# A change to a kernel

A Trainium2 kernel in Tile. Each change is traced through the code before it is run; then its result is given, and at the end why.

## The inputs

From the reference program:

~~~python
D_MODEL = 2048
BATCH = 1
SEQ = 256
DEPTH = 1
D_MIX = D_MODEL
MLSTM_WIDTH = D_MIX // 2
MLSTM_HEADS = 4
MLSTM_HEAD_DIM = MLSTM_WIDTH // MLSTM_HEADS
MLSTM_CHUNK = 128
CONV_WIDTH = 4
S5_WIDTH = D_MIX - MLSTM_WIDTH
S5_GROUP = 16
S5_GROUPS = S5_WIDTH // S5_GROUP
S5_STATE = 64
S5_DT_MIN = 1e-3
S5_DT_MAX = 1e-1
PEER_HEADS = 8
PEER_NKEYS = 128
PEER_EXPERTS = PEER_NKEYS * PEER_NKEYS
PEER_TOPK = 16
PEER_QDIM = 256
PEER_BLOCK = 128
RMS_EPS = 1e-6
N_IN = 4 * MLSTM_WIDTH + 2 * MLSTM_HEADS + S5_WIDTH
HEAD_DIM = 128
SB_HEADS = 6
SB_BLOCK = 128
DIL_GROUPS = ((128, 1), (512, 4), (2048, 16))
DIL_HEADS_PER_GROUP = 2
DIL_HEADS = DIL_HEADS_PER_GROUP * len(DIL_GROUPS)
GLA_HEADS = 4
GLA_DK = 128
GLA_DV = 256
GLA_GATE_RANK = 16
GLA_GATE_TAU = 16.0
GLA_CHUNK = 64
N_BRANCH = 3
D_FF = -(-8 * D_MODEL // (3 * 256)) * 256
N_MOD = 6
EPS = 1e-6
SB_W = SB_HEADS * HEAD_DIM
DIL_W = DIL_HEADS * HEAD_DIM
DIL_OUT_W = DIL_HEADS_PER_GROUP * HEAD_DIM
def setup_inputs(seed=0):
    out = dict(first_inputs(seed))
    for name, value in second_inputs(seed + 1).items():
        if name != "x":
            out[name + "_2"] = value
    return out
def setup_inputs(seed=0):
    import zlib
    import numpy as np
    out = dict(_drawn_inputs(seed))
    spreads = {}
    factors = {'s5_lambda_re': 47.088,
     'norm1_gain_2': 8.0,
     'norm2_gain_2': 8.0,
     'sb_q_gain_2': 34.215,
     'sb_k_gain_2': 30.419,
     'dil_q_gain_2': 8.0,
     'dil_k_gain_2': 8.0,
     'b_gla_a_2': 8.0,
     'gla_out_gain_2': 8.0}
    for name, (base, spread) in spreads.items():
        noise = np.random.default_rng([zlib.crc32(name.encode()), seed]).standard_normal(out[name].shape)
        drawn = base * np.exp(spread * noise) if base else spread * noise
        out[name] = __import__('jax').numpy.asarray(drawn.astype(out[name].dtype))
    for name, factor in factors.items():
        out[name] = (out[name] * factor).astype(out[name].dtype)
    return out
~~~

## The kernel

This version passes the check below. Parts that the changes do not touch are left out, as marked.

~~~python
import math
from contextlib import ExitStack, contextmanager
import numpy as np
import concourse.bass as bass
import concourse.bacc as bacc
import concourse.tile as tile
from concourse import mybir
from concourse.bass_utils import run_bass_kernel_spmd
F32 = mybir.dt.float32
F32R = mybir.dt.float32r
BF16 = mybir.dt.bfloat16
I32 = mybir.dt.int32
U32 = mybir.dt.uint32
U8 = mybir.dt.uint8
AF = mybir.ActivationFunctionType
OP = mybir.AluOpType
AX = mybir.AxisListType
PSUM = bass.MemoryType.PSUM
DRAM = bass.MemoryType.DRAM
D = 2048
T = 256
KD = D // 128
EPS = 1e-6
NEG = -1e30
RC = 1024
MW = 1024
S5G, S5P, S5H = 64, 64, 16
W_IN_TILES = [512, 256, 264] + [512] * 8
W2_TILES = [272, 256] + [512] * 3 + [512] * 3 + [512, 256] + [512] * 3 + [512, 256] + [512] * 2
FT = 44
def pack(w, widths):
    k = w.shape[0]
    out, o = [], 0
    for n in widths:
        out.append(w[:, o:o + n].reshape(k // 128, 128, n).transpose(1, 0, 2).ravel())
        o += n
    assert o == w.shape[1]
    return np.concatenate(out)
def cols(v):
    v = np.asarray(v)
    return np.ascontiguousarray(v.reshape(-1, 128).T)
def rows(v):
    v = np.asarray(v).reshape(1, -1)
    return np.ascontiguousarray(np.broadcast_to(v, (128, v.shape[1])))
def layout(inp):
    a = {k: np.asarray(v) for k, v in inp.items()}
    o = {}
    o["x"] = a["x"][0]
    g1, w = a["norm1_g"][0], a["w_in"][0]
    q, k, v, og, gt, u = np.split(w, [MW, 2 * MW, 3 * MW, 4 * MW, 4 * MW + 8], axis=1)
    w2 = np.concatenate([u, gt, q[:, :512], k[:, :512], v[:, :512], og[:, :512],
                         q[:, 512:], k[:, 512:], v[:, 512:], og[:, 512:]], axis=1)
    o["w_in"] = pack(w2, W_IN_TILES)
# ... lines 54 to 75 left out
    o["peer_u"] = pack(a["peer_u"][0].reshape(128, 128, D).transpose(2, 1, 0).reshape(D, -1), [512] * 32)
# ... lines 77 to 84 left out
    gates = gates.reshape(D, 3, 4, 512)
# ... lines 86 to 88 left out
    wf = a["w_ffn_in_2"][0].reshape(D, 2, 22, 256).transpose(0, 2, 1, 3).reshape(D, -1)
# ... lines 90 to 92 left out
    o["vecs2"] = np.concatenate([cols(a["norm1_gain_2"][0]), cols(a["norm2_gain_2"][0]), cols(a["b_ada_2"][0])] + hg,
# ... lines 94 to 97 left out
class Kern:
    def __init__(self, tc, A, ctx):
        self.tc, self.nc, self.A, self.ctx = tc, tc.nc, A, ctx
        self.side = [[], []]
    def pool(self, name, bufs=1, space=None):
        return self.ctx.enter_context(self.tc.tile_pool(name=name, bufs=bufs, space=space) if space is not None
                                      else self.tc.tile_pool(name=name, bufs=bufs))
    def dump(self, name, ap):
        if name in self.A:
            self.nc.sync.dma_start(self.A[name], ap)
    def add_side(self, gen, q=0):
        self.side[q].append(gen)
    def step(self, n=1):
        for q in self.side:
            for _ in range(n):
# ... lines 113 to 118 left out
    def drain(self):
        while any(self.side):
            self.step()
    def setup(self):
# ... lines 123 to 144 left out
        nc.sync.dma_start(self.vecs, self.A["vecs"])
# ... lines 146 to 148 left out
    def stream(self, raws, sc, splits):
        old = getattr(self, "st", None), getattr(self, "stp", None)
        with self.tc.tile_pool(name="stream", bufs=1) as st:
# ... lines 152 to 154 left out
    def raw(self, src, n):
        r = self.st.tile([128, RC], F32, name="raw", bufs=self.stp[0])
        self.nc.sync.dma_start(r[:, :n], src)
        return r
    def split(self, r, n):
        nc = self.nc
        _, sc, bufs = self.stp
# ... lines 162 to 166 left out
    def gemm(self, wname, widths, KT, xh, xl, cb, steps=1, base=0):
        nc, w = self.nc, self.A[wname]
        off = base
        sc = self.stp[1]
        for i, wn in enumerate(widths):
            P = [self.psG.tile([128, 512], F32, name="g") for _ in range(2)]
            per = RC // wn
            sub = max(1, sc // wn)
            for k0 in range(0, KT, per):
# ... lines 176 to 178 left out
                for j0 in range(0, kn, sub):
                    jn = min(sub, kn - j0)
                    h, l = self.split(r[:, j0 * wn:(j0 + jn) * wn], jn * wn)
                    for j in range(jn):
                        k = k0 + j0 + j
                        hs, ls = h[:, j * wn:(j + 1) * wn], l[:, j * wn:(j + 1) * wn]
                        for tb in range(2):
                            t = slice(tb * 128, tb * 128 + 128)
                            o = P[tb][:, :wn]
                            nc.tensor.matmul(o, xl[:, k, t], hs, start=k == 0, stop=False)
                            nc.tensor.matmul(o, xh[:, k, t], hs, start=False, stop=False)
                            nc.tensor.matmul(o, xh[:, k, t], ls, start=False, stop=k == KT - 1)
# ... lines 191 to 195 left out
        V = self.nc.vector
# ... lines 197 to 203 left out
        V.tensor_tensor(t, r, r, op=OP.mult)
        V.tensor_tensor(t, t, v, op=OP.mult)
        V.tensor_scalar(t, t, -0.5, 1.5, op0=OP.mult, op1=OP.add)
        V.tensor_tensor(r, r, t, op=OP.mult)
        return r
    def transpose4(self, src_aps):
        p = self.bank()
        for i, s in enumerate(src_aps):
            self.nc.tensor.transpose(p[:, i * 128:(i + 1) * 128], s, self.ident)
        return p
    def norm_T(self, X, xh, xl, work, gain, shift=None):
        nc = self.nc
        for tb in range(2):
            sq = work.tile([128, D], F32, name="nsq", bufs=1)
            ss = work.tile([128, 1], F32, name="nss", bufs=2)
            nc.scalar.activation(sq, X[tb], AF.Square, accum_out=ss)
            r = self.rstd(work, ss, D)
            nc.vector.tensor_scalar(sq, X[tb], r, None, op0=OP.mult)
            t = slice(tb * 128, tb * 128 + 128)
            for q in range(4):
                p = self.transpose4([sq[:, (4 * q + i) * 128:(4 * q + i + 1) * 128] for i in range(4)])
                for i in range(4):
                    k = 4 * q + i
                    pi = p[:, i * 128:(i + 1) * 128]
                    g = gain[:, k:k + 1]
                    if shift is None:
                        nc.scalar.activation(xh[:, k, t], pi, AF.Copy, scale=g)
                        nc.vector.scalar_tensor_tensor(xl[:, k, t], pi, g, xh[:, k, t].bitcast(F32),
                                                       op0=OP.mult, op1=OP.subtract)
                    else:
                        s = shift[:, k:k + 1]
                        v = work.tile([128, 128], F32, name="nv", bufs=2)
                        nc.vector.tensor_scalar(v, pi, g, s, op0=OP.mult, op1=OP.add)
                        nc.scalar.activation(xh[:, k, t], v, AF.Copy)
                        nc.vector.tensor_tensor(xl[:, k, t], v, xh[:, k, t].bitcast(F32), op=OP.subtract)
    def s5_params(self, p):
        nc = self.nc
        prm = p.tile([128, 96 + 2048], F32, name="s5prm")
        nc.sync.dma_start(prm, self.A["s5p"])
        lre, lim, ldt = (prm[:, i * 32:(i + 1) * 32] for i in range(3))
        br, bi, cr, ci = (prm[:, 96 + i * 512:96 + (i + 1) * 512].rearrange("p (m h) -> p m h", m=32) for i in range(4))
# ... lines 245 to 248 left out
        V = nc.vector
        dt, mag, th = sm(), sm(), sm()
        nc.scalar.activation(dt, ldt, AF.Exp)
        V.tensor_tensor(mag, lre, dt, op=OP.mult)
        V.tensor_tensor(th, lim, dt, op=OP.mult)
# ... lines 254 to 257 left out
        V.tensor_scalar(k, k, MAGIC, None, op0=OP.subtract)
# ... lines 259 to 274 left out
        V.tensor_tensor(ar, mag, cs, op=OP.mult)
        V.tensor_tensor(ai, mag, sn, op=OP.mult)
        den, t1, t2, fr, fi, am = sm(), sm(), sm(), sm(), sm(), sm()
        V.tensor_tensor(den, lre, lre, op=OP.mult)
        V.tensor_tensor(t1, lim, lim, op=OP.mult)
        V.tensor_tensor(den, den, t1, op=OP.add)
        V.reciprocal(den, den)
        V.tensor_scalar(am, ar, 1.0, None, op0=OP.subtract)
        yield
        V.tensor_tensor(t1, am, lre, op=OP.mult)
        V.tensor_tensor(t2, ai, lim, op=OP.mult)
        V.tensor_tensor(t1, t1, t2, op=OP.add)
        V.tensor_tensor(fr, t1, den, op=OP.mult)
        V.tensor_tensor(t1, ai, lre, op=OP.mult)
        V.tensor_tensor(t2, am, lim, op=OP.mult)
        V.tensor_tensor(t1, t1, t2, op=OP.subtract)
        V.tensor_tensor(fi, t1, den, op=OP.mult)
# ... lines 292 to 310 left out
        V.tensor_copy(cpad[:, 0, :, :16], cr)
        V.tensor_scalar(cpad[:, 1, :, :16], ci, -1.0, None, op0=OP.mult)
        yield
        self.s5 = dict(pw=pw, fr=fr, fi=fi, br=br, bi=bi, cr=cr, ci=ci, cpad=cpad)
# ... lines 315 to 320 left out
    def s5_half(self, p, s, uT=None):
        nc, V, q5 = self.nc, self.nc.vector, self.s5
        pw = q5["pw"]
        ms = slice(16 * s, 16 * s + 16)
# ... lines 325 to 327 left out
        def cmul(dst_r, dst_i, xr, xi, yr, yi):
            bc = lambda z: z[:, :, None].to_broadcast([128, 16, 16])
# ... lines 330 to 345 left out
        for hf in range(2):
            pr = slice(hf * 64, hf * 64 + 64)
            b = self.bank()
            for n4 in range(4):
                for gr in range(4):
                    m = (4 * s + n4) * 4 + gr
                    o = b[gr * 32:gr * 32 + 32, n4 * 128:(n4 + 1) * 128]
                    for r in range(2):
                        nc.tensor.matmul(o, cpad[pr, r, m, :], GB[pr, r, m - 16 * s].rearrange("p j h -> p (j h)"),
                                         start=r == 0, stop=r == 1, skip_group_check=True,
                                         tile_position=(hf * 64, gr * 32))
# ... lines 357 to 361 left out
            q = hf * 2 + s
            dr = p.tile([128, 16, 16], F32, name="s5dr", bufs=1)
            nc.gpsimd.dma_start(dr.rearrange("p g o -> p (g o)"), self.A["s5d"][:, q * 256:(q + 1) * 256])
            V.tensor_tensor(dr, dr, self.dm[:, None, :].to_broadcast([128, 16, 16]), op=OP.mult)
# ... lines 366 to 380 left out
        for q in (2 * s, 2 * s + 1):
            b = self.bank()
            bv = b.rearrange("p (mq r hf x) -> p mq r hf x", mq=2, r=2, hf=2)
            for mq2 in range(2):
# ... lines 385 to 391 left out
                for hf in range(2):
                    for gr in range(4):
                        g = hf * 32 + mq * 4 + gr
                        nc.tensor.matmul(bv[gr * 32:gr * 32 + 32, mq2, :, hf, :], U[:, g, :],
                                         gt[:, gr, :, hf * 64:hf * 64 + 64], start=True, stop=True,
# ... lines 397 to 407 left out
    def s5_main(self, p, ys):
        nc, V = self.nc, self.nc.vector
        U, Vt = self.U, self.Vt
        pw, cr, ci = self.s5["pw"], self.s5["cr"], self.s5["ci"]
        E = nc.gpsimd
        G2s = {}
        def make_g2(s):
            ms = slice(16 * s, 16 * s + 16)
# ... lines 416 to 418 left out
            bc = lambda z: z[:, ms, None].to_broadcast([128, 16, 16])
            for i in range(8):
                xr, xi = pw[:, i, 0], pw[:, i, 1]
                E.tensor_tensor(tA, bc(xr), cr[:, ms], op=OP.mult)
# ... lines 423 to 425 left out
                E.tensor_tensor(tB, bc(xi), cr[:, ms], op=OP.mult)
# ... lines 427 to 441 left out
        for s in range(2):
# ... lines 443 to 445 left out
            for hf in range(2):
                q = hf * 2 + s
# ... lines 448 to 453 left out
                for n4 in range(4):
                    mq = s * 4 + n4
                    for gr in range(4):
                        g = hf * 32 + mq * 4 + gr
# ... lines 458 to 460 left out
                pr = slice(hf * 64, hf * 64 + 64)
                for n4 in range(4):
                    for gr in range(4):
                        m = (s * 4 + n4) * 4 + gr
                        o = b[gr * 32:gr * 32 + 32, n4 * 128:(n4 + 1) * 128]
                        for r in range(2):
                            nc.tensor.matmul(o, S[pr, :, r, m], G2[pr, r, m - 16 * s].rearrange("p i o -> p (i o)"),
                                             start=False, stop=r == 1, skip_group_check=True,
                                             tile_position=(hf * 64, gr * 32))
                h4 = hf * 8 + s * 4
# ... lines 471 to 485 left out
        nc.gpsimd.dma_start(glu.rearrange("p a b c -> p (a b c)"), self.A["glu"])
# ... lines 487 to 496 left out
    def mlstm_gates(self, p, gt):
        nc, V = self.nc, self.nc.vector
# ... lines 499 to 504 left out
        V.tensor_scalar(lf, x, 0.0, None, op0=OP.min)
        V.tensor_tensor(lf, lf, e, op=OP.subtract)
# ... lines 507 to 516 left out
        for c in range(2):
            pt = self.transpose4([r[:, c, h:h + 1].to_broadcast([128, 128]) for h in range(4)])
            rr = p.tile([128, 512], F32, name=f"mg_row{c}")
            nc.scalar.activation(rr, pt, AF.Copy)
            self.rrow.append(rr)
# ... lines 522 to 524 left out
        V.tensor_scalar(mu, mu, 0.0, None, op0=OP.max)
# ... lines 526 to 532 left out
        V.tensor_scalar(cm, self.jp, 0.0, NEG, op0=OP.is_gt, op1=OP.mult)
        self.cm = cm
        yield
    def mlstm_head(self, p, h, qT, kT, V1, hm):
        nc, V = self.nc, self.nc.vector
# ... lines 538 to 549 left out
        for c in range(2):
            t = slice(c * 128, c * 128 + 128)
# ... lines 552 to 597 left out
    def phase_a(self):
        nc, V, A = self.nc, self.nc.vector, self.A
        with ExitStack() as ex:
            xh = self.act.tile([128, KD, T], F32R, name="xh")
            xl = self.act.tile([128, KD, T], F32R, name="xl")
            with self.tc.tile_pool(name="pa0", bufs=1) as p0:
                X = []
                for tb in range(2):
                    x = p0.tile([128, D], F32, name=f"X{tb}")
                    nc.sync.dma_start(x, A["x"][tb * 128:(tb + 1) * 128, :])
                    X.append(x)
                self.norm_T(X, xh, xl, p0, self.vecs[:, 0:16])
            s5 = ex.enter_context(self.tc.tile_pool(name="s5", bufs=1))
# ... lines 611 to 615 left out
            nc.sync.dma_start(bg, A["b_gates"])
            self.add_side(self.s5_params(s5))
# ... lines 618 to 628 left out
            off = self.gemm("w_in", W_IN_TILES[:3], KD, xh, xl, cb_u, steps=1)
            self.dump("d_uT", uT.rearrange("p g j c -> p (g j c)"))
            self.add_side(self.s5_half(s5, 0, uT))
            self.add_side(self.s5_half(s5, 1))
            self.add_side(self.s5_main(s5, ys))
            self.add_side(self.mlstm_gates(mp, gt), 1)
# ... lines 635 to 638 left out
            def cb(i, P):
                half, kind = divmod(i, 4)
                if kind == 3:
# ... lines 642 to 644 left out
                    return self.add_side(fin(half, og), 1)
                if kind == 2:
# ... lines 647 to 650 left out
                    for h in range(2):
                        self.add_side(self.mlstm_head(mp, half * 2 + h, cur[0], cur[1], V1, hm), 1)
# ... lines 653 to 673 left out
            self.gemm("w_in", W_IN_TILES[3:], KD, xh, xl, cb, steps=2, base=off)
            self.drain()
            self.dump("d_ys", ys.rearrange("p a b -> p (a b)"))
            self.dump("d_hm", hm[1])
            mix_h = self.act.tile([128, KD, T], F32R, name="xh")
            mix_l = self.act.tile([128, KD, T], F32R, name="xl")
            nc.scalar.activation(mix_h[:, 8:16], ys, AF.Copy)
            V.tensor_tensor(mix_l[:, 8:16], ys, mix_h[:, 8:16].bitcast(F32), op=OP.subtract)
            for q in range(2):
                for tb in range(2):
                    z = hm[tb][:, q * 512:(q + 1) * 512]
                    b = self.transpose4([z[:, n * 128:(n + 1) * 128] for n in range(4)])
                    t = slice(tb * 128, tb * 128 + 128)
                    for n in range(4):
                        k = q * 4 + n
                        g = self.vecs[:, 48 + k:49 + k]
                        bn = b[:, n * 128:(n + 1) * 128]
                        nc.scalar.activation(mix_h[:, k, t], bn, AF.Copy, scale=g)
                        V.scalar_tensor_tensor(mix_l[:, k, t], bn, g, mix_h[:, k, t].bitcast(F32),
                                               op0=OP.mult, op1=OP.subtract)
        return mix_h, mix_l
    def mixer_out(self, X, mix_h, mix_l):
        nc, V, A = self.nc, self.nc.vector, self.A
        for tb in range(2):
            nc.sync.dma_start(X[tb], A["x"][tb * 128:(tb + 1) * 128, :])
        def cb_out(i, P):
            for tb in range(2):
                xs = X[tb][:, i * 512:(i + 1) * 512]
                V.tensor_tensor(xs, xs, P[tb], op=OP.add)
# ... lines 703 to 709 stand in the diff
        nc.scalar.activation(cr, cr, AF.Silu)
        w = self.A["w_ada"]
        for j in range(j0, j1):
            nb, hf = divmod(j, 2)
# ... lines 714 to 720 stand in the diff
        nc.sync.dma_start(sk.rearrange("p a b -> p (a b)"), A["subk"])
        v16, i16 = self.v16, self.i16
        def topk(sc, tb, hp):
            v, ix = v16[:, tb, hp], i16[:, tb, hp]
            V.max(v[:, 0:8], sc)
            V.max_index(ix[:, 0:8], v[:, 0:8], sc)
            s2 = p.tile([128, 128], F32, name="sc2", bufs=2)
            V.match_replace(s2, v[:, 0:8], sc, -3.0e38)
            V.max(v[:, 8:16], s2)
            V.max_index(ix[:, 8:16], v[:, 8:16], s2)
        def tops(i, tb, sc):
            for n in range(4):
                topk(sc[:, n * 128:(n + 1) * 128], tb, i * 4 + n)
                yield
        def cb(i, P):
            for tb in range(2):
                s = p.tile([128, 512], F32, name="pev", bufs=2)
                nc.scalar.activation(s, P[tb], AF.Copy)
                b = self.transpose4([s[:, n * 128:(n + 1) * 128] for n in range(4)])
                qt = p.tile([128, 512], F32, name="pqt", bufs=2)
# ... lines 741 to 747 left out
                self.add_side(tops(i, tb, sc))
        self.gemm("wq", [512] * 4, KD, xh, xl, cb)
    def peer_choose(self, ws):
        nc, V = self.nc, self.nc.vector
# ... lines 752 to 762 left out
        for tb in range(2):
# ... lines 764 to 770 left out
            for i0, ni, nj in self.CAND:
                for dst, src in ((cs, vv), (ce, fi)):
                    V.tensor_tensor(dst[:, :, o:o + ni * nj].rearrange("p h (i j) -> p h i j", i=ni),
                                    src[:, 0, :, i0:i0 + ni, None].to_broadcast([128, 8, ni, nj]),
                                    src[:, 1, :, None, 0:nj].to_broadcast([128, 8, ni, nj]), op=OP.add)
# ... lines 776 to 790 left out
            for h in range(8):
                oh = w(16, 50)
                V.tensor_tensor(oh, self.iota[:, None, 0:50].to_broadcast([128, 16, 50]),
                                pf[:, h, :, None].to_broadcast([128, 16, 50]), op=OP.is_equal)
                V.tensor_tensor(oh, oh, ce[:, h, None, :].to_broadcast([128, 16, 50]), op=OP.mult)
# ... lines 796 to 807 left out
            V.tensor_tensor(tv, tv, mx[:, :, None].to_broadcast([128, 8, 16]), op=OP.subtract)
# ... lines 809 to 811 left out
            V.tensor_tensor(tv, tv, mx[:, :, None].to_broadcast([128, 8, 16]), op=OP.mult)
            yield
            b = self.transpose4([ef[:, 0], ef[:, 1], tv.rearrange("p h k -> p (h k)")])
            t = slice(tb * 128, tb * 128 + 128)
# ... lines 816 to 819 left out
    def peer_u(self, p, AT, xh, xl):
        nc, V = self.nc, self.nc.vector
# ... lines 822 to 836 left out
        self.gemm("peer_u", [512] * 32, KD, xh, xl, cb)
        self.drain()
    def peer_gates(self, AT):
        nc, V, E = self.nc, self.nc.vector, self.nc.gpsimd
        O1 = self.v16.rearrange("p a b c -> p (a b c)").rearrange("p (n t i) -> p n t i", n=2, t=2)
        O2 = self.i16.rearrange("p a b c -> p (a b c)").bitcast(F32).rearrange("p (n t i) -> p n t i", n=2, t=2)
        io = self.iota[:, None, :].to_broadcast([128, 2, 128])
        for t0 in range(0, T, 4):
            b = self.bank()
            for n in range(2):
                t = slice(t0 + 2 * n, t0 + 2 * n + 2)
                bc = lambda z: z[:, t, None].to_broadcast([128, 2, 128])
# ... lines 849 to 868 left out
    def peer_v(self, p, AT, steps=1):
        nc, V = self.nc, self.nc.vector
        P = [[(self.psG if n < 2 else self.psS).tile([128, 512], F32, name="g" if n < 2 else "b") for n in range(4)]
             for tb in range(2)]
        v = self.A["peer_v"]
        sc = self.stp[1]
        for i2 in range(128):
# ... lines 876 to 879 left out
            for hf in range(D // RC):
                r = self.raw(bass.AP(tensor=v.tensor, offset=v.offset + i2 * D + hf * RC,
                                     ap=[[128 * D, 128], [1, RC]]), RC)
                for s0 in range(0, RC, sc):
                    h, l = self.split(r[:, s0:s0 + sc], sc)
                    for n2 in range(sc // 512):
                        hs, ls = h[:, n2 * 512:(n2 + 1) * 512], l[:, n2 * 512:(n2 + 1) * 512]
                        n = (hf * RC + s0) // 512 + n2
                        for tb in range(2):
                            o = P[tb][n]
                            t = slice(tb * 128, tb * 128 + 128)
                            nc.tensor.matmul(o, w[:, 1, t], hs, start=i2 == 0, stop=False)
                            nc.tensor.matmul(o, w[:, 0, t], hs, start=False, stop=False)
                            nc.tensor.matmul(o, w[:, 0, t], ls, start=False, stop=i2 == 127)
                self.step(steps)
        self.drain()
        return P
    def phase_b(self, pa_out):
        nc, V, A = self.nc, self.nc.vector, self.A
        tp = self.tc.tile_pool
        with tp(name="pb", bufs=1) as p:
            self.i1T, self.i2T, self.wT = (p.tile([128, T], F32, name=f"p{n}T") for n in range(3))
            self.v16 = p.tile([128, 2, 16, 16], F32, name="v16")
            self.i16 = p.tile([128, 2, 16, 16], U32, name="i16")
            with tp(name="px", bufs=1) as px, self.stream(4, 1024, 2):
                X = [px.tile([128, D], F32, name=f"X{tb}") for tb in range(2)]
                if pa_out is not None:
                    self.add_side(self.ada(px.tile([128, 2, D], F32, name="adaw"), 0, 60), 1)
                    self.mixer_out(X, *pa_out)
                else:
                    for tb in range(2):
                        nc.sync.dma_start(X[tb], A["h1"][tb * 128:(tb + 1) * 128])
                        nc.gpsimd.dma_start(self.h1d[tb * 128:(tb + 1) * 128], X[tb])
                    self.add_side(self.ada(px.tile([128, 2, D], F32, name="adaw"), 0, 60), 1)
                xh = self.act.tile([128, KD, T], F32R, name="xh")
                xl = self.act.tile([128, KD, T], F32R, name="xl")
                self.norm_T(X, xh, xl, px, self.vecs[:, 16:32])
                self.peer_scores(px, xh, xl)
                self.drain()
            with tp(name="pu", bufs=1) as pu, self.stream(4, 512, 3):
                AT = pu.tile([128, 2, T, 64], F32, name="AT")
                self.add_side(self.peer_choose(AT[:, 1].rearrange("p a b -> p (a b)")))
                self.add_side(self.peer_gates(AT))
                self.peer_u(pu, AT, xh, xl)
# ... lines 924 to 930 stand in the diff
                    nc.gpsimd.dma_start(h1[:, tb], self.h1d[tb * 128:(tb + 1) * 128])
                for tb in range(2):
                    for n in range(4):
                        z = h1[:, tb, n * 512:(n + 1) * 512]
                        V.tensor_tensor(z, z, P[tb][n], op=OP.add)
        def final_norm(p):
            X = []
            fg = self.act.tile([128, 2, D], F32, name="xl")
            nc.gpsimd.dma_start(fg[:, 0], A["fg_row"])
            for tb in range(2):
                x = p.tile([128, D], F32, name=f"X{tb}")
                ss = p.tile([128, 1], F32, name="fss", bufs=2)
                nc.scalar.activation(fg[:, 1], h1[:, tb], AF.Square, accum_out=ss)
                r = self.rstd(p, ss, D, "frs")
                V.scalar_tensor_tensor(x, h1[:, tb], r, fg[:, 0], op0=OP.mult, op1=OP.mult)
                X.append(x)
            return X
        return final_norm
    def modulation(self):
        nc, V = self.nc, self.nc.vector
        p = self.xp
        v2 = self.v2 = p.tile([128, 32 + 96 + 6], F32, name="vecs2")
        nc.gpsimd.dma_start(v2, self.A["vecs2"])
        mod = p.tile([128, 96], F32, name="mod")
        mv = self.macc.rearrange("p (n h) -> p n h", h=2)
        V.tensor_tensor(mod, mv[:, :, 0], mv[:, :, 1], op=OP.add)
        V.tensor_tensor(mod, mod, v2[:, 32:128], op=OP.add)
        self.mod = [mod[:, i * 16:(i + 1) * 16] for i in range(6)]
        self.gain = []
        for i in range(2):
            g = p.tile([128, 16], F32, name=f"gain{i}")
            V.tensor_scalar(g, self.mod[3 * i + 1], 1.0, None, op0=OP.add)
            V.tensor_tensor(g, g, v2[:, i * 16:(i + 1) * 16], op=OP.mult)
            self.gain.append(g)
    def gate_row(self, p, i):
        g = p.tile([128, D], F32, name="grow")
        for q in range(4):
            b = self.transpose4([self.mod[3 * i + 2][:, 4 * q + n:4 * q + n + 1].to_broadcast([128, 128])
                                 for n in range(4)])
            self.nc.scalar.activation(g[:, q * 512:(q + 1) * 512], b, AF.Copy)
        return g
    def masks(self, p):
        nc, V = self.nc, self.nc.vector
        jp = self.jp
        self.sbm = p.tile([128, 384], F32, name="sbm")
        V.memset(self.sbm, 1.0)
        for c in (0, 2):
            V.tensor_scalar(self.sbm[:, c * 128:(c + 1) * 128], jp, 0.0, None, op0=OP.is_gt)
        self.tris = p.tile([128, 128], F32, name="tris")
        V.tensor_scalar(self.tris, jp, 0.0, None, op0=OP.is_lt)
        di = p.tile([128, 384], I32, name="T5")
        V.tensor_scalar(di[:, 0:128], jp, -1.0, None, op0=OP.mult)
        V.tensor_scalar(di[:, 128:256], jp, -1.0, 128.0, op0=OP.mult, op1=OP.add)
        V.tensor_scalar(di[:, 256:384], jp, -1.0, None, op0=OP.mult)
        df = p.tile([128, 384], F32, name="hsq")
        V.tensor_copy(df, di)
        yield
        self.dbias = []
        for g, dil in enumerate((1, 4, 16)):
            m = p.tile([128, 384], F32, name="w0", bufs=2)
            V.tensor_scalar(m, df, 0.0, NEG, op0=OP.is_lt, op1=OP.mult)
# ... lines 992 to 1003 left out
            for hh in range(2):
# ... lines 1005 to 1007 left out
                self.dbias.append(b)
# ... lines 1009 to 1013 left out
        V.tensor_tensor(ii, ii, jj, op=OP.bitwise_xor)
# ... lines 1015 to 1017 left out
        V.tensor_scalar(m2, jp, 0.0, 1000.0, op0=OP.is_lt, op1=OP.mult)
        V.tensor_tensor(xf, xf, m2, op=OP.add)
        self.glm = []
        for lv in range(-1, 6):
            m = p.tile([128, 128], U8, name=f"glm{lv + 1}")
            V.tensor_scalar(m, xf, float(2 ** (lv + 1)), None, op0=OP.is_lt)
            self.glm.append(m)
# ... lines 1025 to 1028 left out
    def headnorm(self, p, s, n):
        nc, V = self.nc, self.nc.vector
# ... lines 1031 to 1036 left out
        V.tensor_tensor(sv, sv, r[:, :, None].to_broadcast([128, n, 128]), op=OP.mult)
    def sb_head(self, p, h):
        nc, V = self.nc, self.nc.vector
# ... lines 1040 to 1051 left out
        V.scalar_tensor_tensor(lb, z, 0.0, e, op0=OP.min, op1=OP.subtract)
        V.tensor_tensor(z, lb, z, op=OP.subtract)
        V.tensor_tensor(z, z, self.sbm, op=OP.mult)
# ... lines 1055 to 1061 left out
        V.tensor_tensor(lb, lb, self.sbm, op=OP.mult)
# ... lines 1063 to 1067 left out
        self.put_ob(h, slice(0, 256), b[:, 0:256])
        yield
    def put_ob(self, k, t, src, scale=None):
        nc, V = self.nc, self.nc.vector
# ... lines 1072 to 1078 left out
    def dil_pair(self, p, hh):
        nc, V = self.nc, self.nc.vector
# ... lines 1081 to 1083 left out
        for g in range(3):
# ... lines 1085 to 1092 left out
            for tb, s in enumerate((slice(0, 128), slice(128, 384))):
# ... lines 1094 to 1096 left out
            for tb, s in enumerate((slice(0, 128), slice(128, 384))):
# ... lines 1098 to 1100 left out
            E.append(e)
# ... lines 1102 to 1105 left out
        V.tensor_tensor(lse, lse, m[:, None, :].to_broadcast([128, 3, 2]), op=OP.subtract)
# ... lines 1107 to 1109 left out
        V.tensor_tensor(sm, sm, m[:, None, :].to_broadcast([128, 3, 2]), op=OP.mult)
        V.reciprocal(sm, sm)
        V.tensor_tensor(sm, sm, lse, op=OP.mult)
        yield
        pts = []
        for g in range(3):
            e = E[g]
            for tb, s in enumerate((slice(0, 128), slice(128, 384))):
# ... lines 1118 to 1121 left out
            pts.append(pt)
# ... lines 1123 to 1128 left out
        self.put_ob(6 + hh, slice(0, 256), o[:, 0:256])
        yield
    def gla(self, p, aT):
        nc, V, E = self.nc, self.nc.vector, self.nc.gpsimd
        wa = p.tile([16, 512], F32, name="T5")
        nc.gpsimd.dma_start(wa, self.A["w_gla_a"])
        ba = p.tile([128, 512], F32, name="hsq")
        nc.gpsimd.dma_start(ba, self.A["b_gla_a"])
# ... lines 1137 to 1157 left out
        caus = self.tri[:, None, :].to_broadcast([128, 4, 128])
        def pairs(blocks, qe, ke, mask):
            for bi, (jb, ib) in blocks:
# ... lines 1161 to 1170 left out
                else:
                    V.copy_predicated(SC[:, bi], mask[:, None, :].to_broadcast([128, 4, 128]), bv)
        diag = ((0, (0, 0)), (1, (1, 1)))
        C4 = C.rearrange("p h (n c) -> p h n c", c=64)
        for lv in (7, 6, 5, 4, 3, 2, 1, 0):
# ... lines 1176 to 1178 left out
            if lv < 6:
                hb = 2 ** lv
                for h in range(4):
                    cv = C[:, h].rearrange("p (n c) -> p n c", c=2 * hb)
                    V.tensor_tensor(Dt[:, h].rearrange("p (n c) -> p n c", c=2 * hb), cv,
                                    cv[:, :, hb - 1:hb].to_broadcast([128, T // (2 * hb), 2 * hb]), op=OP.subtract)
                V.scalar_tensor_tensor(Dt, Dt, -1.0, Dt, op0=OP.mult, op1=OP.min)
            else:
                D4 = Dt.rearrange("p h (n c) -> p h n c", c=64)
                last = lambda n: C4[:, :, n, 63:64].to_broadcast([128, 4, 64])
# ... lines 1189 to 1219 left out
                sq = p.tile([128, 256], F32, name="w0", bufs=2)
                ss = p.tile([128, 1], F32, name="gss", bufs=2)
                nc.scalar.activation(sq, b[:, :256], AF.Square, accum_out=ss)
                r = self.rstd(p, ss, 256, "grs")
                V.tensor_scalar(o, b[:, :256], r, None, op0=OP.mult)
                yield
    def gla_out(self, half, rg):
        nc, V = self.nc, self.nc.vector
        for tb in range(2):
            z = self.oG[:, tb, half * 512:(half + 1) * 512]
            V.tensor_tensor(z, z, rg[:, tb], op=OP.mult)
            b = self.transpose4([z[:, n * 128:(n + 1) * 128] for n in range(4)])
            for n in range(4):
                self.put_ob(8 + half * 4 + n, slice(tb * 128, tb * 128 + 128), b[:, n * 128:(n + 1) * 128],
                            self.v2[:, 132 + n % 2:133 + n % 2])
            yield
    def phase_c(self, get_x):
        nc, V, A = self.nc, self.nc.vector, self.A
        tp = self.tc.tile_pool
        self.xp = self.pool("xp")
        x2d = self.dram.tile([T, D], F32, name="x2d")
        self.modulation()
        with self.stream(4, 1024, 2), ExitStack() as ex2:
            with tp(name="pn", bufs=1) as pn:
                X = get_x(pn)
                for tb in range(2):
                    nc.gpsimd.dma_start(x2d[tb * 128:(tb + 1) * 128], X[tb])
                xh = self.act.tile([128, KD, T], F32R, name="xh")
                xl = self.act.tile([128, KD, T], F32R, name="xl")
                self.norm_T(X, xh, xl, pn, self.gain[0], self.mod[0])
            with ExitStack() as ex:
                w = ex.enter_context(tp(name="pat", bufs=1))
                self.obh = w.tile([128, 16, T], F32R, name="obh")
                self.obl = w.tile([128, 16, T], F32R, name="obl")
                self.gqk = w.tile([128, 12, T], F32, name="T1")
                self.vgla = w.tile([128, 2, 1024], F32, name="T2")
                self.oG = w.tile([128, 2, 1024], F32, name="oG")
                aT = w.tile([16, T], F32, name="aT")
                for _ in self.masks(w):
                    pass
                def heads(P, n, dst, h0, gains):
                    for tb in range(2):
                        s = w.tile([128, 512], F32, name="pev", bufs=2)
                        nc.scalar.activation(s[:, :n * 128], P[tb][:, :n * 128], AF.Copy)
                        self.headnorm(w, s[:, :n * 128], n)
                        b = self.transpose4([s[:, i * 128:(i + 1) * 128] for i in range(n)])
                        for i in range(n):
                            nc.scalar.activation(dst[:, h0 + i, tb * 128:(tb + 1) * 128], b[:, i * 128:(i + 1) * 128],
                                                 AF.Copy, scale=gains(h0 + i))
                sbg = lambda h: self.v2[:, 128 + h // 6:129 + h // 6]
                dlg = lambda h: self.v2[:, 130 + h // 6:131 + h // 6]
                def qk_cols(P, c0, n, h0, scale):
# ... lines 1272 to 1277 left out
                def cb(i, P):
# ... lines 1279 to 1290 left out
                    elif i < 5:
                        for tb in range(2):
                            nc.scalar.activation(self.vgla[:, tb, (i - 3) * 512:(i - 2) * 512], P[tb], AF.Copy)
                        if i == 4:
                            self.add_side(self.gla(w, aT))
# ... lines 1296 to 1300 left out
                    elif i < 10:
                        wd = 512 if i == 8 else 256
                        for tb in range(2):
                            nc.scalar.activation(self.vsb[:, tb, (i - 8) * 512:(i - 8) * 512 + wd], P[tb][:, :wd], AF.Copy)
                        for h in (range(4), range(4, 6))[i - 8]:
                            self.add_side(self.sb_head(w, h))
                    elif i < 13:
                        if i == 10:
                            self.dqk = w.tile([128, 12, T], F32, name="T1")
                            self.vdil = w.tile([128, 2, 768], F32, name="T2")
                        heads(P, 4, self.dqk, 4 * (i - 10), dlg)
                    elif i < 15:
                        wd = 512 if i == 13 else 256
                        for tb in range(2):
                            nc.scalar.activation(self.vdil[:, tb, (i - 13) * 512:(i - 13) * 512 + wd], P[tb][:, :wd],
                                                 AF.Copy)
                        if i == 14:
                            for hh in range(2):
                                self.add_side(self.dil_pair(w, hh))
                    else:
                        if i == 15:
                            self.rg = w.tile([128, 2, 2, 512], F32, name="T3")
                        rg = self.rg[:, i - 15]
                        for tb in range(2):
                            nc.scalar.activation(rg[:, tb], P[tb], AF.Silu)
                        self.add_side(self.gla_out(i - 15, rg))
                self.gemm("w_in_2", W2_TILES, KD, xh, xl, cb)
                yh = yl = None
                bases = (0, 768 * D, 1024 * D)
                yb = []
                for n in range(4):
                    gates = w.tile([128, 2, 3, 512], F32, name=("T1", "T3")[n % 2])
                    def cb_g(i, P):
                        for tb in range(2):
                            nc.scalar.activation(gates[:, tb, i], P[tb], AF.Sigmoid)
                    self.gemm("w_gates", [512] * 3, KD, xh, xl, cb_g, base=n * 3 * D * 512)
                    if n == 0:
                        self.drain()
                        yb = [w.tile([128, 4, 512], F32, name=nm) for nm in ("T2", "oG")]
                        self.dump("d_ob", self.obh.rearrange("p a b -> p (a b)").bitcast(F32))
                    for br, (k0, kn) in enumerate(((0, 6), (6, 2), (8, 8))):
                        def cb_b(i, P):
                            for tb in range(2):
                                g = gates[:, tb, br]
                                y = yb[n // 2][:, n % 2 * 2 + tb]
                                if br == 0:
                                    V.tensor_tensor(y, g, P[tb], op=OP.mult)
                                else:
                                    V.tensor_tensor(g, g, P[tb], op=OP.mult)
# ... lines 1350 to 1352 left out
                yh = self.act.tile([128, KD, T], F32R, name="xh")
                yl = self.act.tile([128, KD, T], F32R, name="xl")
                for n in range(4):
                    for tb in range(2):
                        t = slice(tb * 128, tb * 128 + 128)
                        b = self.transpose4([yb[n // 2][:, n % 2 * 2 + tb, i * 128:(i + 1) * 128] for i in range(4)])
                        bv = b.rearrange("p (k t) -> p k t", k=4)
                        nc.scalar.activation(yh[:, 4 * n:4 * n + 4, t], bv, AF.Copy)
                        V.tensor_tensor(yl[:, 4 * n:4 * n + 4, t], bv, yh[:, 4 * n:4 * n + 4, t].bitcast(F32),
                                        op=OP.subtract)
            px = ex2.enter_context(tp(name="px2", bufs=1))
            X = [px.tile([128, D], F32, name=f"X{tb}") for tb in range(2)]
            for tb in range(2):
                nc.gpsimd.dma_start(X[tb], x2d[tb * 128:(tb + 1) * 128])
            with tp(name="po", bufs=1) as p:
                gr = self.gate_row(p, 0)
                def cb_o(i, P):
                    for tb in range(2):
                        s = slice(i * 512, (i + 1) * 512)
                        y = p.tile([128, 512], F32, name="oy", bufs=2)
                        V.tensor_tensor(y, gr[:, s], P[tb], op=OP.mult)
                        V.tensor_tensor(X[tb][:, s], X[tb][:, s], y, op=OP.add)
                self.gemm("w_out_2", [512] * 4, KD, yh, yl, cb_o)
                xh = self.act.tile([128, KD, T], F32R, name="xh")
                xl = self.act.tile([128, KD, T], F32R, name="xl")
                self.norm_T(X, xh, xl, p, self.gain[1], self.mod[3])
                for tb in range(2):
                    self.dump(f"d_x{tb}", X[tb])
            with tp(name="pf", bufs=1) as p:
                fh = p.tile([128, FT, T], F32R, name="fh")
                fl = p.tile([128, FT, T], F32R, name="fl")
                def cb_f(i, P):
                    for tb in range(2):
                        t = slice(tb * 128, tb * 128 + 128)
                        s = p.tile([128, 256], F32, name="fs", bufs=2)
                        nc.scalar.activation(s, P[tb][:, 0:256], AF.Silu)
                        V.tensor_tensor(s, s, P[tb][:, 256:512], op=OP.mult)
                        b = self.transpose4([s[:, n * 128:(n + 1) * 128] for n in range(2)])
                        bv = b[:, :256].rearrange("p (k t) -> p k t", k=2)
                        h = fh[:, 2 * i:2 * i + 2, t]
                        nc.scalar.activation(h, bv, AF.Copy)
                        V.tensor_tensor(fl[:, 2 * i:2 * i + 2, t], bv, h.bitcast(F32), op=OP.subtract)
                self.gemm("w_ffn_in", [512] * 22, KD, xh, xl, cb_f)
                gr = self.gate_row(p, 1)
                def cb_z(i, P):
                    for tb in range(2):
                        s = slice(i * 512, (i + 1) * 512)
                        y = p.tile([128, 512], F32, name="oy", bufs=2)
                        V.tensor_tensor(y, gr[:, s], P[tb], op=OP.mult)
                        V.tensor_tensor(y, X[tb][:, s], y, op=OP.add)
                        nc.gpsimd.dma_start(A["out"][tb * 128:(tb + 1) * 128, s], y)
                self.gemm("w_ffn_out", [512] * 4, FT, fh, fl, cb_z)
def build(tc, A, phases="abc"):
    with ExitStack() as ctx:
        k = Kern(tc, A, ctx)
        k.setup()
        k.h1d = k.dram.tile([T, D], F32, name="h1d")
        if "a" in phases:
            with k.stream(4, 1024, 2):
                pa = k.phase_a()
        else:
            pa = None
        if phases == "a":
            with tc.tile_pool(name="px", bufs=1) as px, k.stream(4, 1024, 2):
                k.mixer_out([px.tile([128, D], F32, name=f"X{tb}") for tb in range(2)], *pa)
            return k.dump("out", k.h1d)
        if "b" in phases:
            X = k.phase_b(pa)
        else:
            with k.stream(4, 1024, 2):
                for _ in k.ada(k.act.tile([128, 2, D], F32, name="xl"), 0, 192):
                    pass
            def X(p):
                X = [p.tile([128, D], F32, name=f"X{tb}") for tb in range(2)]
                for tb in range(2):
                    k.nc.sync.dma_start(X[tb], A["x2"][tb * 128:(tb + 1) * 128])
                return X
        if "c" in phases:
            k.phase_c(X)
        else:
            with tc.tile_pool(name="pz", bufs=1) as p:
                X = X(p)
                for tb in range(2):
                    k.nc.sync.dma_start(A["out"][tb * 128:(tb + 1) * 128], X[tb])
_CACHE = {}
def kernel(**inputs):
    arrays = layout(inputs)
    nc = bacc.Bacc("TRN2", target_bir_lowering=False, num_devices=1)
    A = {k: nc.dram_tensor(f"in_{k}", v.shape, mybir.dt.from_np(v.dtype), kind="ExternalInput").ap()
         for k, v in arrays.items()}
    A["out"] = nc.dram_tensor("out_0", (T, D), F32, kind="ExternalOutput").ap()
    with tile.TileContext(nc) as tc:
        build(tc, A)
    r = run_bass_kernel_spmd(nc, [{f"in_{k}": v for k, v in arrays.items()}], core_ids=[0])
    return r.results[0]["out_0"].reshape(1, T, D)
~~~

## The check

Each version is built for the chip and then run in the instruction-level simulator with its race detector on. The run must end, and the outputs must be finite and agree with the reference within bounds. A version can fail by a data race, a semaphore race, a deadlock, NaN or inf, wrong values, a read of memory that it has not written, or a refusal by the build. The simulator fills memory that was never written with NaN and refuses most reads of bytes that still belong to an earlier tile. Tile gives a tile its slot at its first write; tiles of one tag take their slots in the order in which the code first writes them, while other ready work may be reordered; a deadlock over slots is found when the kernel is built. The race detector takes semaphore waits and drains, with what follows from them, as order. Queue order serves between TensorE's matmuls and transposes, except in the row-tile case below; on another engine it does not order a compute instruction's write after an earlier compute instruction's read, whatever the distance. It also counts as data races, when nothing orders them, two engines on one PSUM bank and 32-partition quadrant, reads included; two matmuls from different row tiles of one tiling mode into one bank and quadrant; and two Pool instructions in which different Q7 cores both read or both write the same 16 partitions, the cores being counted from each operand's start partition. A wait on an engine's compute instruction covers its earlier compute instructions. Most reads of SBUF or PSUM bytes last written under another tensor's name are refused, padding included.

## Change 1, to the kernel above

~~~diff
--- before.py
+++ after.py
@@ -703,7 +703,7 @@
                 nc.gpsimd.dma_start(self.h1d[tb * 128:(tb + 1) * 128, i * 512:(i + 1) * 512], xs)
         self.gemm("w_out", [512] * 4, KD, mix_h, mix_l, cb_out)
     CAND = ((0, 1, 16), (1, 1, 8), (2, 1, 5), (3, 1, 4), (4, 1, 3), (5, 3, 2), (8, 8, 1))
-    def ada(self, z, j0, j1):
+    def ada(self, z, j0, j1, every=1):
         nc = self.nc
         cr, jk = z[:, 0], z[:, 1, 0:RC]
         nc.gpsimd.dma_start(cr, bass.AP(tensor=self.A["c"].tensor, offset=self.A["c"].offset, ap=[[0, 128], [1, D]]))
@@ -714,7 +714,8 @@
             r = self.raw(w[nb * 128:(nb + 1) * 128, hf * RC:(hf + 1) * RC], RC)
             nc.vector.scalar_tensor_tensor(jk, r, 1.0, cr[:, hf * RC:(hf + 1) * RC], op0=OP.mult, op1=OP.mult,
                                            accum_out=self.macc[:, j:j + 1])
-            yield
+            for _ in range(every):
+                yield
     def peer_scores(self, p, xh, xl):
         nc, V, A = self.nc, self.nc.vector, self.A
         sk = p.tile([128, 2, 128], F32, name="sk")
@@ -924,7 +925,7 @@
                 for n, z in enumerate((self.i1T, self.i2T, self.wT)):
                     self.dump(f"d_p{n}", z)
                 self.dump("d_AT", AT.rearrange("p a b c -> p (a b c)"))
-                self.add_side(self.ada(self.act.tile([128, 2, D], F32, name="xl"), 60, 192), 1)
+                self.add_side(self.ada(self.act.tile([128, 2, D], F32, name="xl"), 60, 124, 4), 1)
                 P = self.peer_v(pu, AT, steps=1)
                 h1 = self.act.tile([128, 2, D], F32, name="xh")
                 for tb in range(2):
~~~

### Trace

1. Hunks in order.
 - `ada` gains `every=1`. No buffer is named.
 - The lone `yield` becomes `every` yields after each column. Tiles stay as they were: `raw`, `z`, `self.macc`.
 - The call in `phase_b` goes from `60, 192` to `60, 124, 4`. Its `z` is the `xl` tile of `self.act`, on side queue 1. The column range written in `self.macc` shrinks.

2. Does the default leave the other callers alone? `self.ada(..., 0, 60)` in `phase_b` takes every=1, so `range(1)` yields once per column as before. The other printed call, `k.ada(..., 0, 192)`, sits in `build` under the branch without "b". `kernel` calls `build(tc, A)` with phases "abc", so that branch does not run.

3. Does the extra yielding lose work? The new call makes 64 columns at 4 yields each, about 256 resumptions.
 - `peer_v` runs `self.step(steps)` once per `i2` with steps=1, 128 in all, so about 32 columns are issued inside the loop.
 - `peer_v` then ends with `self.drain()`, and `while any(self.side): self.step()` goes on until the queue is empty. The lines inside `step` that resume and drop generators are left out. On the printed `drain`, all 64 columns are issued before `P` is returned.

4. Do slots of `raw` collide under the new pacing? Each column calls `self.raw`, which writes the tile by DMA, and one `scalar_tensor_tensor` reads it before any yield. No raw tile is held across a yield. The added yields only put more `peer_v` raw tiles between two of `ada`'s, and both users follow write then read in code order. With `bufs=self.stp[0]` slots, each reuse waits on a reader already traced. Nothing here forms a cycle.

5. Is `xl` free in time? `z` is first written by the DMA into `cr`, on the generator's first resumption, after `peer_u` has been traced. After `peer_v`, `final_norm` allocates `fg` under the same name `xl`, and `drain` has already traced the last use of `z`. The order matches the one before the change. The Vector instruction itself is unchanged: two SBUF inputs at partition 0 and a [128,1] accumulator output.

6. Which columns of `macc` are written? The write is `accum_out=self.macc[:, j:j+1]`.
 - First call: j = 0, 1, ..., 59.
 - Second call: j = 60 (nb=30, hf=0), 61, ..., a middle one j = 92 (nb=46, hf=0), and last j = 123 (nb=61, hf=1).
 - The loop is `range(j0, j1)`, so j = 124 to 191 are never issued. No printed line adds another call on the "abc" path, and the diff has no further hunk.

7. Who reads them? `modulation` views `self.macc` with `"p (n h) -> p n h", h=2` and runs `V.tensor_tensor(mod, mv[:, :, 0], mv[:, :, 1], op=OP.add)` into `mod` of [128, 96]. That reads 96 × 2 = 192 columns.
 - For n = 0 it reads 0 and 1, for n = 61 it reads 122 and 123, both written.
 - For n = 62 it reads 124 and 125, and for n = 95 it reads 190 and 191, none written by `ada`.
 - The missing part is 34 of the 96 `mod` columns.

8. Do those columns matter? `self.mod[3]` covers 48 to 63, so its last two are affected. `self.mod[4]` (64 to 79) and `self.mod[5]` (80 to 95) are lost whole. `mod[4]` feeds `gain[1]` and, with `mod[3]`, the second `norm_T` of `phase_c`. `mod[5]` feeds `gate_row(p, 1)`, which multiplies every `w_ffn_out` result in `cb_z`. All of this reaches `A["out"]`.

9. What stands in the unwritten columns? The allocation of `macc` is in left-out lines, and whether a memset clears it cannot be seen. Each column's sum was delivered by one instruction over the full 192, so the earlier version needed no clear. Without one, the add in step 7 reads SBUF bytes never written, which hold NaN. With one, 34 columns of modulation fall back to `b_ada_2` alone, and the output is finite but wrong.

10. Weighing: pacing, slots and operands close. The shortened range is certain on every schedule, since no order of instructions fills columns 124 to 191. The first meeting point is the add at the head of `modulation`, forecast as a read of memory never written. Wrong values come second, should an unseen line clear `macc`.

Verdict before the run: it reads memory that it has not written, or goes out of bounds (chance of passing: 2 in 100).

### Result

The version read memory that it had not written, or went out of bounds.

~~~text
RuntimeError: Attempt to read data for sbuf tensor macc_81 (id: 12) accessed memory that's partially uninitialized
~~~

## Trying a fix

Steps 6, 7 and 9 found it: the message's `macc_81` is `self.macc`, partially uninitialized because the bound 124 leaves columns 124 to 191 unwritten before `modulation` adds all 192. The repair restores the bound 192 in the same call and keeps the pace of 4.

~~~diff
--- before.py
+++ after.py
@@ -926,5 +926,5 @@
                     self.dump(f"d_p{n}", z)
                 self.dump("d_AT", AT.rearrange("p a b c -> p (a b c)"))
-                self.add_side(self.ada(self.act.tile([128, 2, D], F32, name="xl"), 60, 124, 4), 1)
+                self.add_side(self.ada(self.act.tile([128, 2, D], F32, name="xl"), 60, 192, 4), 1)
                 P = self.peer_v(pu, AT, steps=1)
                 h1 = self.act.tile([128, 2, D], F32, name="xh")
~~~

The calls 0 to 59 and 60 to 191 write all 192 columns. At 4 yields each, 132 columns take about 528 resumptions; some 32 columns come in the 128 steps of `peer_v`, about 100 in its `self.drain()`, before `modulation` is traced. The long drain only cycles `raw` slots whose readers are already traced, and no tile is added. A hidden second fault is unlikely. Chance of passing: 95 in 100.

The patched version passed the check.

The run confirms that columns 60 to 191 at pace 4 pass; the patched version was not run on a chip. It cures the fault and gives up the range's end at 124. The forecast's "some 32 columns come in the 128 steps" is false: `self.step(steps)` stands inside `for hf in range(D // RC)`, which gives 256 steps, about 64 columns, and leaves about 68, not "about 100", to `self.drain()`. These counts take it that the left-out lines of `step` resume the generator once per step and that the left-out lines of `peer_v` add no step; the cure does not rest on them.

## Why change 1 failed

The deciding rule is the checker's: a Vector instruction such as this add may not read bytes that nothing has written. Before the change, the bound 192 in the second call protected the add in `modulation`, since both calls together filled every column. A chip would be harmed too (not run): the code never computes those 68 sums, yet the second `norm_T` of `phase_c` uses 36 of them and `gate_row(p, 1)` the other 32 for the output.

The trace in hindsight. The forecast was right. Steps 6 and 7 decided it, and their counts hold, as do the 64 columns and about 256 resumptions of step 3. Step 3 is false in its pacing: `self.step(steps)` runs twice per `i2`, 256 times in all, so about all 64 columns, not 32, are issued inside the loop. The verdict does not depend on that count, but the first try's forecast repeated it for the patched version. Step 9 left open whether an unseen line clears `macc`. The message settles that no clear covered all the unissued columns, so the finite-but-wrong alternative does not arise.

To carry over. When a generator's column range is shortened or its work is spread over later phases, list the columns every call writes and compare them with the columns each reader takes at its place in the code.
